# A change to a kernel

A Trainium2 kernel in raw Bass. Each change is traced through the code before it is run; then its result is given, and at the end why.

## The inputs

From the reference program:

~~~python
D_MODEL = 2048
BATCH = 1
SEQ = 256
DEPTH = 1
HEAD_DIM = 128
BRANCH_W = D_MODEL // 2
N_BRANCH = 3
NSA_HEADS = BRANCH_W // HEAD_DIM
NSA_KV_HEADS = NSA_HEADS // 4
NSA_GROUP = NSA_HEADS // NSA_KV_HEADS
CMP_BLOCK = 32
CMP_STRIDE = 16
SEL_BLOCK = 64
SEL_TOPK = 16
WINDOW = 512
Q_BLOCK = 128
SEL_QCHUNK = 16
SB_HEADS = BRANCH_W // HEAD_DIM
HG_DK = 128
HG_DV = 128
HG_HEADS = BRANCH_W // HG_DV
HG_CHUNK = 64
D_FF = 256 * ((8 * D_MODEL // 3 + 255) // 256)
CONV_W = 3
REL_BUCKETS = 32
REL_MAX_DIST = 128
EPS = 1e-6
NEG = -1e30
TINY = 1e-30
NSA_Q = NSA_HEADS * HEAD_DIM
NSA_KV = NSA_KV_HEADS * HEAD_DIM
NSA_GATE = 3 * NSA_HEADS
SB_W = SB_HEADS * HEAD_DIM
HG_KW = HG_HEADS * HG_DK
HG_VW = HG_HEADS * HG_DV
SPLIT_SIZES = (NSA_Q,) + (NSA_KV,) * 6 + (NSA_GATE,) + (SB_W,) * 3 + (HG_KW, HG_KW, HG_VW, HG_VW, N_BRANCH * D_MODEL)
IN_COLS = sum(SPLIT_SIZES)
N_HEADS = 4
BRANCH_WIDTH = N_HEADS * HEAD_DIM
N_BRANCHES = 4
DIFF_DIM = HEAD_DIM // 2
IDX_HEADS = 16
def setup_inputs(seed=0):
    out = dict(first_inputs(seed))
    for name, value in second_inputs(seed + 1).items():
        if name != "x":
            out[name + "_2"] = value
    return out
def setup_inputs(seed=0):
    import zlib
    import numpy as np
    out = dict(_drawn_inputs(seed))
    spreads = {}
    factors = {'norm_attn': 3.96,
     'nsa_q_gain': 8.0,
     'nsa_k_gain': 8.0,
     'cmp_pos': 8.0,
     'rel_bias': 7.347,
     'hg_norm_gain': 8.0,
     'norm_ffn': 4.158,
     'conv_b': 4.206,
     'diff_lq1_2': 64.0,
     'diff_lk1_2': 6.183,
     'diff_lq2_2': 42.048,
     'diff_lk2_2': 31.096,
     'diff_subln_w_2': 42.788,
     'norm_w_2': 3.713,
     'fox_b_f_2': 8.0}
    for name, (base, spread) in spreads.items():
        noise = np.random.default_rng([zlib.crc32(name.encode()), seed]).standard_normal(out[name].shape)
        drawn = base * np.exp(spread * noise) if base else spread * noise
        out[name] = jnp.asarray(drawn.astype(out[name].dtype))
    for name, factor in factors.items():
        out[name] = (out[name] * factor).astype(out[name].dtype)
    return out
~~~

## The kernel

This version passes the check below. Parts that the changes do not touch are left out, as marked.

~~~python
from contextlib import ExitStack
import math
import concourse.bass as bass
import numpy as np
from concourse import mybir
F32 = mybir.dt.float32
F32R = mybir.dt.float32r
I32 = mybir.dt.int32
ALU = mybir.AluOpType
ACT = mybir.ActivationFunctionType
AX = mybir.AxisListType.X
T = 256
P = 128
D = 2048
KT = D // P
HEADS = 8
KV = 2
# ... lines 18 to 31 left out
RING = 4
# ... lines 33 to 43 left out
N_HG = 32
N_CW = 4
WOVEN = (0, 1, 0, 0, 1, 0)
N_G = 16
N_Y = 8
N_O = 16
N_UP = 2 * FT
N_DN = FT
N_B = 57
N_Z = 16
N_Y2 = 4
# ... lines 55 to 58 left out
B_HG = B_SB2 + N_SB - N_SB1
B_G = B_HG + N_HG
B_G0 = B_G + 2 * N_G
B_Y = B_G0 + N_G
B_O = B_Y + 3 * N_Y
B_UP = B_O + N_O
B_DN = B_UP + N_UP
B_B = B_DN + N_DN
B_Z = B_B + N_B
B_G2 = B_Z + N_Z
B_Y2 = B_G2 + 4 * N_G
B_O2 = B_Y2 + 4 * N_Y2
N_BLOCKS = B_O2 + N_O
B_SUMS2 = B_G2 + 44
B_V0 = 16
V_GROUPS = (B_V0, B_HG - 8, B_HG - 4, B_HG + 16, B_HG + 20) + tuple(B_B + 8 + 12 * i for i in range(HEADS2))
N_VALUES = len(V_GROUPS)
V_GROUPS += tuple(range(B_G, B_Y, 4)) + tuple(range(B_G2, B_Y2, 4))
Y_GROUPS = tuple(range(B_Y, B_O, 4))
N_U = 4
# ... lines 79 to 86 left out
def use(n):
    v = 2 * sum(n >= g + 4 for g in V_GROUPS)
    if n < B_WOVEN + len(WOVEN):
        return n - v - WOVEN[:max(0, n - B_WOVEN)].count(0)
    n -= max(0, min(n - B_Y, 3 * N_Y)) + max(0, min(n - B_Y2, 4 * N_Y2))
    if n <= B_DN - 3 * N_Y:
        return n - v - N_CW
    return n - v - N_CW - N_DN
def stream_index(n):
    if isinstance(n, int) and B_WOVEN <= n < B_WOVEN + len(WOVEN):
        k = n - B_WOVEN
        return (B_WOVEN, B_SB2)[sum(WOVEN[:k])] if WOVEN[k] else B_CW + WOVEN[:k].count(0)
# ... lines 99 to 123 left out
def build(nc, wstream, xT_d, const_d, vec_d, tab_d, hot_d, out):
# ... lines 125 to 129 left out
    with ExitStack() as ctx:
# ... lines 131 to 141 left out
        def small(name, cols, dt=F32):
            t = at(name, [P, cols], top[0], dt)
            top[0] += (cols * 4 + 31) // 32 * 32
# ... lines 145 to 155 left out
        XV = [[at(f"XV{i}{j}", [P, 8, P], o_ar + a * TILE, F32R) for j, a in enumerate(two)] for i, two in enumerate(((8, 72), (12, 16)))]
# ... lines 157 to 170 left out
        ACTX = at("ACTX", [P, 2, FT, T], o_ar, F32R)
        ACTH, ACTL = ACTX[:, 0, :, :], ACTX[:, 1, :, :]
# ... lines 173 to 177 left out
        UX = [at(f"UX{i}", [P, KT + d, T], o_ar + a * TILE, F32R) for i, (a, d) in enumerate(zip((40, 24, 8), U_STEP))]
        UH = [u[:, 0:KT, :] for u in UX]
# ... lines 180 to 211 left out
        gps = [ctx.enter_context(nc.psum_tensor(f"gemm{i}", [P, 512], F32)) for i in range(2)]
        M = ctx.enter_context(nc.psum_tensor("mix", [P, 6, 512], F32))
        OUT_AT = (0, 1, 2, 4, 8, 12, KT)
        def token_half(h):
            return slice(h * P, h * P + P)
        sums = [M[:, b, 0:T] for b in (5, 5, 0, 5)]
        def early_bank(r, j):
            if r == 0:
                return gps[j % 8][:, :] if j % 8 < 2 else M[:, (1, 2, 3, 4, 0, 5)[j % 8 - 2], :]
            return gps[(use((0, B_UP, B_B)[r]) + j) % 2][:, :] if j % 6 < 2 else M[:, j % 6 - 1, :]
        def y_banks(u):
            return M[:, 2 * (u % 2):2 * (u % 2) + 2, :]
        def down_bank(c):
# ... lines 225 to 237 stand in the diff
            first = B_G + 16 * (k // 4) + 8 * (k % 4 // 2) + k % 2
            return slice(first, first + 8, 2) if B_G <= g < B_Y else slice(g, g + 4)
        def unit_tiles(view, u):
            return view[:, 8 * (u // 2) + u % 2:8 * (u // 2) + 8:2, :]
        def gate_bank(g, t):
            b = pair_of_group(g)
            return M[:, b + t, :] if b else gps[(use(g) + t) % 2][:, :]
        def turn_banks(q):
            return [gps[c][:, :] if q == 1 else M[:, (4 if q < 3 else 0) + c, :] for c in range(2)]
        def halves(bank):
            return bank.rearrange("p (c t) -> p t c", c=2)
        names = """gains_in ones_in const_in tab_in bias_rows bias_evac row_out bias_out
 sq_ready sq_sum acc_ready xg_ready xg_h xg_l f_taps hp_ready rstd_ready ss_ready ln_ready fin_out hh_ready h_ready
 fin_sq warm_zero hi_ready lo_ready hi_piece lo_piece x_high x_low gemm_done evac_done
# ... lines 252 to 258 left out
 o_h o_l y1_out y1_sum g_sig y2_out y2_sum mg_t mg_h mg_l x_back x_saved
# ... lines 260 to 264 left out
 head_sq sum_hi head_ss head_rstd""".split()
# ... lines 266 to 286 left out
        def blocks(eng, n0, count, body, step=None, per=0):
            loops = count // RING
            if loops > 1:
                with eng.Fori(0, loops) as it:
# ... lines 291 to 293 left out
                    for j in range(RING):
                        body(it * RING + (n0 + j), (n0 + j) % RING, it + (n0 + j) // RING, it * RING + j, j)
# ... lines 296 to 303 left out
            for j in range(done, count):
                body(n0 + j, (n0 + j) % RING, (n0 + j) // RING, j, j)
# ... lines 306 to 316 left out
        def x_done(group, name, i):
            return (s[group], i // 4 + 1) if i % 4 == 3 else (s[name], 3 * (i // 4) + i % 4 + 1)
# ... lines 319 to 345 left out
        def ks(m):
# ... lines 347 to 369 left out
        def _(sp):
# ... lines 371 to 391 left out
            def spill(layer, k):
                g = (B_G, B_G2)[layer] + 4 * k
                for t in range(2):
                    sp.wait_ge(s["evac_done"], use(g) + t + 1)
# ... lines 396 to 421 left out
            reloads(B_WOVEN + len(WOVEN) + 1, B_G)
            for n in range(B_G, B_G0 + 1):
                reload(n, n % RING, n // RING, 0, 0)
                if n > B_G and (n - B_G) % 4 == 0:
                    spill(0, (n - B_G) // 4 - 1)
# ... lines 427 to 432 left out
            for k, (a, b) in enumerate(zip(OUT_AT, OUT_AT[1:])):
# ... lines 434 to 438 left out
        def _(pool):
# ... lines 440 to 469 left out
            for k in range(4):
                beside(B_Y + 2 + k)
                gates_back(0, GL[:, :], k)
            for k in range(4):
                beside(B_Y + N_Y + k)
                if k == 0:
                    pool.wait_ge(s["y1_out"], N_U)
                gates_back(1, SCR[:, :], k)
            for k in range(4):
                beside(B_Y + 2 * N_Y + k)
                pool.dma_start(XT1[:, quarter(k), :], xT_d[:, quarter(k), :]).then_inc(s["x_back"], 16)
            for k in range(4):
                pool.wait_ge(s["evac_done"], use(B_O + 4 * k + 4))
# ... lines 483 to 491 left out
            for half, done in enumerate((8, 16)):
# ... lines 493 to 496 left out
            for k in range(3 * HEADS2):
# ... lines 498 to 500 left out
                elif k == 1:
                    pool.wait_ge(s["evac_done"], use(B_Z))
# ... lines 503 to 508 left out
            for i in range(-7, 4 * N_Y2 - 2):
# ... lines 510 to 520 left out
        def _(pe):
            def mm3(ps, w, mh, ml, slot, first, last, **kw):
                pe.matmul(ps, whi[slot][:, w], mh, start=first, stop=False, **kw)
                pe.matmul(ps, whi[slot][:, w], ml, start=False, stop=False, **kw)
                return pe.matmul(ps, wlo[slot][:, w], mh, start=False, stop=last, **kw)
            def mm2(bank, w, mh, mx, slot, first, last):
                def high():
                    return pe.matmul(bank.rearrange("p (c t) -> p c t", c=2), whi[slot][:, w], mx, start=first, stop=last)
                def low():
                    return pe.matmul(bank[:, 0:T], wlo[slot][:, w], mh, start=False, stop=False)
# ... lines 531 to 535 left out
            def cols(t):
                return slice(t * P, (t + 1) * P)
            def group(bank, ks, total, w, mh, mx, slot):
                def high(k):
                    return pe.matmul(bank.rearrange("p (c t) -> p c t", c=2), whi[slot][:, w(k)], mx(k), start=k == 0, stop=k == total - 1)
                def low(k):
                    return pe.matmul(bank[:, 0:T], wlo[slot][:, w(k)], mh(k), start=False, stop=False)
                ends = ks[-1] == total - 1
                ahead = [k for k in ks if k == 0] if ends else ks
                for k in ahead:
                    ins = high(k)
                for k in ks:
                    ins = low(k)
                for k in ks:
                    if k not in ahead:
                        ins = high(k)
                return ins
            def project(n0, count, mh, ml, fresh=None):
                u0 = use(n0)
                def body(n, slot, turn, i, j):
                    pe.wait_ge(s["lo_ready"], n + 1)
                    u, bank = u0 + i, (u0 + j) % 2
                    if not (isinstance(u, int) and u < 2):
                        pe.wait_ge(s["evac_done"], u - 1)
                    for q in range(4 if fresh else 1):
                        ks = range(4 * q, 4 * q + 4) if fresh else range(KT)
                        if fresh:
                            pe.wait_ge(fresh[0], fresh[1] + q + 1)
                        ins = group(gps[bank][:, :], ks, KT, cols, mh, ml, slot)
                    ins.then_inc(s["gemm_done"], 1)
                blocks(pe, n0, count, body)
            def values(n, fresh=None):
                g, slot = group_of(n), n % RING
                b, u = n - g, use(g)
# ... lines 570 to 574 left out
                if b == 0 and g == B_G + 8:
# ... lines 576 to 578 left out
                for t in range(2):
                    if b == 0 and bank_free(g, t):
                        pe.wait_ge(s["evac_done"], bank_free(g, t))
                    bank = gate_bank(g, t).rearrange("p (c f) -> p c f", c=4)
                    for k in range(4):
                        kk = 4 * b + k
                        xh, xl = HH[:, kk, cols(t)], HL[:, kk, cols(t)]
                        if t and B_HG < g < B_G:
# ... lines 587 to 595 left out
            def unit_block(ps, n, k0, total, xh, xl):
# ... lines 597 to 599 left out
                for t in range(2):
                    bank = ps[t].rearrange("p (c f) -> p c f", c=4)
                    for k in range(4):
                        h, l = xh(k0 + k, cols(t)), xl(k0 + k, cols(t))
                        pe.matmul(bank, h, wh[:, k], start=k0 + k == 0, stop=False)
                        pe.matmul(bank, l, wh[:, k], start=False, stop=False)
                        ins = pe.matmul(bank, h, wl[:, k], start=False, stop=k0 + k == total - 1)
                ins.then_inc(s["gemm_done"], 1)
            def merged_turn(sem, done, free, mg, u, banks):
                pe.wait_ge(sem, done)
                if free:
                    pe.wait_ge(s["mg_l"], free)
# ... lines 612 to 616 left out
            def turn1(u):
                merged_turn(s["y1_sum"], N_U + u + 1, u, MG1, u, [M[:, 4 + c, :] for c in range(2)])
            def turn2(q):
                merged_turn(s["y2_sum"], 2 * N_Y2 + q + 1, N_U + 1 if q == 2 else None, MG2, q, turn_banks(q))
            def branch(b):
                x = OX[b % 2]
                for i in range(N_Y):
                    n, u, h = B_Y + b * N_Y + i, i // 2, i % 2
                    unit = N_U * b + u
                    pe.wait_ge(s["lo_ready"], n + 1)
                    if h == 0 and unit >= 2:
                        pe.wait_ge(s["y1_out"], unit - 1)
                    unit_block([M[:, 2 * (u % 2) + t, :] for t in range(2)], n, 4 * h, 8, lambda k, w: x[:, k, w],
                               lambda k, w: x[:, 8 + k, w])
# ... lines 631 to 652 stand in the diff
                return HX[:, k::KT, :]
            def ux(r, k):
                return UX[r][:, k::U_STEP[r], :]
            at = [0]
            def advance(count, fresh=None):
                while count:
                    if group_of(at[0]) is not None:
                        values(at[0], fresh)
                        n = 1
                    else:
                        n = min(count, plain_end(at[0], N_BLOCKS) - at[0])
                        project(at[0], n, hk, xk, fresh=fresh)
                    at[0] += n
                    count -= n
# ... lines 667 to 676 left out
            def early(r, n0, began, count):
                for j in range(began, began + count):
                    n = n0 + j
# ... lines 680 to 684 left out
                    if j > (7 if r == 0 else 5):
                        pe.wait_ge(s["evac_done"], use(n0) + j - (7 if r == 0 else 5))
                    ins = group(early_bank(r, j), range(KT), KT, cols, lambda k: UH[r][:, k, :], lambda k: ux(r, k), n % RING)
# ... lines 688 to 696 left out
            def piece(n, q):
                pe.wait_ge(*piece_done("lo", n, q))
                if n:
                    ins = group(early_bank(0, n), range(4 * q, 4 * q + 4), KT, cols, lambda k: UH[0][:, k, :], lambda k: ux(0, k), n)
                for k in range(4 * q, 4 * q + 4) if n == 0 else ():
                    pe.wait_ge(*x_done("xg_l", "x_low", k))
                    ins = mm2(early_bank(0, n), cols(k), UH[0][:, k, :], ux(0, k), n, k == 0, k == KT - 1)
# ... lines 704 to 710 left out
            for h in range(2):
                pe.wait_ge(*half_done("lo", h))
                ins = group(early_bank(0, 3), range(8 * h, 8 * h + 8), KT, cols, lambda k: UH[0][:, k, :], lambda k: ux(0, k), 3)
# ... lines 714 to 721 left out
            n, u = N_NSA - 1, use(N_NSA - 1)
            pe.wait_ge(s["lo_ready"], n + 1)
            pe.wait_ge(s["evac_done"], u - 1)
            for k in range(KT):
                ins = pe.matmul(gps[u % 2][0:56, :].rearrange("p (c t) -> p c t", c=2), whi[n % RING][:, k * P:k * P + 56], xk(k),
# ... lines 727 to 739 left out
            for b in range(N_CW):
# ... lines 741 to 743 left out
                for i in range(BT):
                    l = (b % 2) * BT + i
                    h = M[0:64, 0, j * P:(j + 1) * P]
                    pe.matmul(h, blkX[:, j, l, :], whi[n % RING][:, cols(i)], start=l == 0, stop=False)
                    ins = pe.matmul(h, blkX[:, j, l, :], wlo[n % RING][:, cols(i)], start=False, stop=l == CMP_L - 1)
# ... lines 749 to 819 left out
            for h in range(HEADS):
# ... lines 821 to 825 left out
                for part in sb_parts(h):
                    pe.matmul(M[:, b, 0:SEG], negge[:, :], part, start=False, stop=False, skip_group_check=True)
# ... lines 828 to 832 left out
                    pe.wait_ge(s["sb_out"], h - 1)
                pe.matmul(M[:, b + 1, 0:T], A[:, 36 + h, 0:P], aa[:, 0:T], start=True, stop=False)
                pe.matmul(M[:, b + 1, P:T], A[:, 36 + h, P:T], aa[:, T:SEG], start=False, stop=True).then_inc(s["sb_o"], 1)
                advance(1)
            advance(B_G + 1 - at[0])
            pe.wait_ge(s["evac_done"], use(B_G))
            pe.wait_ge(s["sb_out"], HEADS)
            advance(1)
            for lv in range(8):
                if lv == 0:
# ... lines 843 to 848 stand in the diff
                    ins.then_inc(s["hg_d"], 1)
                else:
                    advance(HG_STEP)
                pe.wait_ge(s["hg_x2"], lv + 1)
                if lv:
                    pe.wait_ge(s["hg_a"], lv)
                for h in range(HEADS):
                    w = slice(h * P, h * P + P)
                    ins = pe.matmul(M[:, (4 if lv == 7 else 0) + h // 4, (h % 4) * P:(h % 4) * P + P], KS[:, w], QS[:, w],
                                    start=True, stop=True)
                ins.then_inc(s["hg_c"] if lv == 7 else s["hg_s"], 1)
            advance(2)
            pe.wait_ge(s["hg_a"], 8)
            pe.wait_ge(s["hg_cc"], 1)
            pe.wait_ge(s["evac_done"], use(B_G0) + 2)
            cross = tiles(16, 20)
            for h in range(HEADS):
                o, w = M[:, h // 2, (h % 2) * T:(h % 2) * T + T], slice(h * P, h * P + P)
                pe.matmul(o[:, 0:P], A[:, 60 + h, 0:P], AA0[:, w], start=True, stop=True)
# ... lines 868 to 874 stand in the diff
                ins = sum_parts(M[:, b, :], hg_hi[:, c], hg_lo[:, c])
            ins.then_inc(s["head_ss"], 1)
            advance(B_Y - at[0])
# ... lines 878 to 886 stand in the diff
            project(B_UP + EARLY[1] + 1, N_UP - EARLY[1] - 1, hk, xk)
            pe.wait_ge(s["f_lo"], FT - 2)
            def down(c, kk, k, slot, low, first=False, last=False):
                one = isinstance(k, int)
                if low:
                    mh = ACTH[:, k, :] if one else ACTH[:, bass.ds(k, 1), :].rearrange("p o t -> p (o t)")
                    return pe.matmul(down_bank(c)[:, 0:T], wlo[slot][:, cols(kk * 8 + c)], mh, start=False, stop=False)
                mx = ACTX[:, :, k, :] if one else ACTX[:, :, bass.ds(k, 1), :].rearrange("p a o t -> p a (o t)")
                return pe.matmul(halves_of(down_bank(c)), whi[slot][:, cols(kk * 8 + c)], mx, start=first, stop=last)
            def halves_of(bank):
# ... lines 897 to 904 left out
            for half in range(2):
                n0 = B_DN + half * (N_DN // 2)
                pe.wait_ge(s["lo_ready"], n0 + 1)
                for c in (2, 3, 4, 5, 6, 7, 0, 1) if half == 0 else range(8):
                    if half == 1:
                        pe.wait_ge(s["xd_done"], c + 1)
                    elif c == 0:
                        pe.wait_ge(s["evac_done"], use(B_DN))
                    for kk in range(2):
                        down(c, kk, kk, n0 % RING, False, first=kk == 0)
                for c in range(8):
                    for kk in range(2):
                        ins = down(c, kk, kk, n0 % RING, True)
                ins.then_inc(s["gemm_done"], 1)
                blocks(pe, n0 + 1, N_DN // 2 - 3, down_block)
                n1 = n0 + N_DN // 2 - 2
                pe.wait_ge(s["lo_ready"], n1 + 1)
                for b, c in ((0, 0), (0, 1), (0, 2), (0, 3), (1, 0), (0, 4), (1, 1), (0, 5), (1, 2), (0, 6), (1, 3), (0, 7),
                             (1, 4), (1, 5), (1, 6), (1, 7)):
                    if b and c == 0:
                        pe.wait_ge(s["lo_ready"], n1 + 2)
                        pe.wait_ge(s["f_lo"], FT)
                    for low in (True, False):
                        for kk in range(2):
                            ins = down(c, kk, FT - 4 + 2 * b + kk, (n1 + b) % RING, low, last=b == 1 and kk == 1)
                    if b == 0 and c == 7:
                        ins.then_inc(s["gemm_done"], 1)
                    if b and c < 7:
# ... lines 933 to 939 stand in the diff
            norm_sums(2)
            early(2, B_B, 3, EARLY[2] - 3)
            at[0] = B_B + EARLY[2]
            advance(4, (s["h_ready"], 8))
            advance(B_Z + 1 - at[0])
            pe.wait_ge(s["evac_done"], use(B_Z))
            advance(2)
            for t in range(2):
                ins = turn(M[:, 4, t * 32:t * 32 + 20], A[64:84, 56, t * P:t * P + P], 20, 64)
            ins.then_inc(s["fox_mm"], 1)
# ... lines 950 to 1018 left out
                pe.matmul(M[:, 3, P:T], v[:, P:T], pt[:, T:SEG], start=False, stop=True).then_inc(s["att_o"], 1)
            advance(B_Y2 - at[0])
            for i in range(4 * N_Y2):
                n = B_Y2 + i
                if i in (0, N_Y2):
                    pe.wait_ge(s["y_l"], 4 if i else 1)
                pe.wait_ge(s["lo_ready"], n + 1)
                if i >= 2:
                    pe.wait_ge(s["y2_out"], i - 1)
                k0 = 4 * (i // N_Y2)
                unit_block([M[:, 2 * (i % 2) + t, :] for t in range(2)], n, 0, 4, lambda k, w: YH[:, k0 + k, w],
# ... lines 1030 to 1036 stand in the diff
            n = N_BLOCKS - 1
            pe.wait_ge(s["lo_ready"], n + 1)
            for k in range(KT):
                ins = mm3(M[:, 0, 0:T], cols(k), HH[:, k, :], HL[:, k, :], n % RING, k == 0, k == KT - 1)
            ins.then_inc(s["gemm_done"], 1)
            pe.wait_ge(s["acc_ready"], 3)
            for h in range(2):
                sum_half(h, sqsum, True)
            for h in range(2):
                pe.wait_ge(s["fin_sq"], h + 1)
                sum_half(h, sqt, False).then_inc(s["ss_ready"], 1)
        @block.scalar
        def _(act):
# ... lines 1050 to 1061 left out
            def plain(n0, count, take=None):
                def body(n, slot, turn, i, j):
                    ahead(n, slot, turn)
                    if take:
                        take(n, (use(n0) + j) % 2, i, j, turn - (n0 + j) // RING)
                blocks(act, n0, count if n0 + count < N_BLOCKS else count - AHEAD, body)
                if n0 + count >= N_BLOCKS:
                    for j in range(count - AHEAD, count):
                        body(n0 + j, (n0 + j) % RING, (n0 + j) // RING, j, j)
            def to_scratch(n, bank, i, j, it):
                g = group_of(n)
                if n == g + 3:
                    act.wait_ge(s["evac_done"], use(g) + 2)
                    c = (g - B_G0) // 4
                    f(SCR[:, c * 1024:(c + 1) * 1024], SCR[:, c * 1024:(c + 1) * 1024], ACT.Sigmoid).then_inc(s["g0_sig"], 1)
            stages = ((0, B_G0, lambda i: None), (B_G0, B_Y, lambda i: to_scratch), (B_B, B_Y2, lambda i: None))
            at = [0]
            def advance(count):
                while count:
                    first, end, take = [x for x in stages if x[0] <= at[0] < x[1]][0]
                    n = min(count, end - at[0], 1 if first == B_G0 else count)
                    plain(at[0], n, take(at[0] - first))
                    at[0] += n
                    count -= n
# ... lines 1086 to 1093 left out
            def early_high(r, count, c):
                act.wait_ge(s["xg_ready"], count)
                f(UH[r][:, c, :], XG[r][:, c, :], ACT.Copy).then_inc(s["xg_h"], 1)
            def early(r, n0):
                for j in range(EARLY[r]):
                    if r or j > 3:
                        ahead(n0 + j, (n0 + j) % RING, (n0 + j) // RING)
# ... lines 1101 to 1106 left out
                act.wait_ge(s["evac_done"], use(n0 + EARLY[r]))
# ... lines 1108 to 1111 left out
            def x_high(i):
                f(UH[0][:, i, :], XT[:, i, :], ACT.Identity, scale=gain(0, i)).then_inc(x_done("xg_h", "x_high", i)[0], 1)
# ... lines 1114 to 1149 left out
            act.wait_ge(s["evac_done"], use(B_SB))
# ... lines 1151 to 1186 left out
            def nsa_exps(h):
                act.wait_ge(s["att_max"], h + 1)
                seg = [SE[:, 0:T], SE[:, SEG:SEG + T], SE[:, T:SEG], SE[:, SEG + T:768], sc[:, 0:15], sc[:, 16:23]]
                for i, e in enumerate(seg):
# ... lines 1191 to 1229 left out
            advance(B_G - at[0])
            act.wait_ge(s["evac_done"], use(B_G))
# ... lines 1232 to 1247 left out
                    f(qs(m), seconds(HF, m), ACT.Exp)
                f(KS, KS, ACT.Exp).then_inc(s["hg_x1"], 1)
            decays(0)
            act.wait_ge(s["hg_kq"], 1)
            f(diag_hi[:, :], SCR[:, 0:2048], ACT.Copy).then_inc(s["sum_hi"], 1)
            advance(HG_STEP)
            for lv in range(1, 8):
                advance(1)
                decays(lv)
                advance(HG_STEP - 1)
# ... lines 1258 to 1264 stand in the diff
                ins = f(heads_of(tiles(44, 52), t), o[:, :, t * P:t * P + P], ACT.Copy)
            me.mark(ins)
            advance(1)
# ... lines 1268 to 1274 stand in the diff
            advance(1)
            me.hold()
            f(tiles(36, 44), tiles(36, 44), ACT.Exp, scale=-0.5).then_inc(s["head_rstd"], 1)
            def operand(n):
                if n == 1:
                    act.wait_ge(s["o_l"], 1)
                if n == 2:
                    act.wait_ge(s["gemm_done"], B_Y + N_Y)
                o = (0, 20, 44)[n]
                f(OH[n % 2][:, :, :], A[:, o:o + 8, :], ACT.Copy).then_inc(s["o_h"], 1)
# ... lines 1285 to 1291 left out
            def turned_high(q):
                act.wait_ge(s["mg_t"], N_U + q + 1)
                for c, bank in enumerate(turn_banks(q)):
# ... lines 1295 to 1302 left out
            advance(B_Y - at[0])
            plain(B_Y, N_Y)
            operand(2)
            for i in range(N_Y):
                if i % 2 == 0:
                    gate(0, GL, (i // 2,))
                plain(B_Y + N_Y + i, 1)
            for i in range(N_Y):
# ... lines 1311 to 1314 left out
                plain(B_Y + 2 * N_Y + i, 1)
            unit_high(3)
            def xg_high(n, bank, i, j, it):
                act.wait_ge(s["xg_ready"], i + 1)
                f(pick_tile(UH[1], i), pick_tile(XG[1], i), ACT.Copy).then_inc(s["xg_h"], 1)
            plain(B_O, N_O - 1, xg_high)
            xg_high(B_UP - 1, 0, N_O - 1, 0, 0)
            plain(B_UP - 1, 1)
            def conv(n, bank, i, j):
                act.wait_ge(s["evac_done"], i + (use(B_UP) + 1))
# ... lines 1325 to 1331 left out
                if j % 2:
                    pair = half(i, j)
                    act.wait_ge(s["f_taps"], pair * 2 + 1)
                    f(fsig[(j // 2) % 2][:, :], cbuf[:, (j // 2) % 2, 0, :], ACT.Sigmoid).then_inc(s["f_exp"], 1)
                    if not (isinstance(pair, int) and pair < 1):
                        hi(pair - 1, (j // 2 + 1) % 2)
            def hi(pair, b):
                act.wait_ge(s["f_act"], pair + 1)
                dst = ACTH[:, pair, :] if isinstance(pair, int) else ACTH[:, bass.ds(pair, 1), :].rearrange("p o t -> p (o t)")
# ... lines 1341 to 1345 left out
            def up(n, slot, turn, i, j):
                ahead(n, slot, turn)
                conv(n, (use(B_UP) + j) % 2, i, j)
            for i in range(EARLY[1]):
                j = i % 4
                ahead(B_UP + i, (B_UP + i) % RING, (B_UP + i) // RING)
                if i == 0:
                    root(1)
                conv(B_UP + i, (use(B_UP) + i) % 2, i, j)
                if i in HIGH_AT[1]:
                    high(1, HIGH_AT[1].index(i))
            with act.Fori(EARLY[1] // 4, N_UP // 4) as it:
                pair_of[0] = it
                for j in range(4):
                    up(it * 4 + (B_UP + j), (B_UP + j) % RING, it + (B_UP + j) // RING, it * 4 + j, j)
# ... lines 1361 to 1371 left out
            plain(B_B - 1, 1)
            early(2, B_B)
            at[0] = B_B + EARLY[2]
# ... lines 1375 to 1400 left out
            def exps(i):
                act.wait_ge(s["att_max"], HEADS + i + 1)
                for c in range(2 if i // HEADS2 == 2 else 1):
                    e = SCR[:, 2048 + c * SEG:2048 + c * SEG + SEG]
                    for t, w in enumerate((slice(0, T), slice(T, SEG))):
# ... lines 1406 to 1409 left out
            for i in range(4 * HEADS2):
# ... lines 1411 to 1419 left out
                if i in (HEADS2 - 1, HEADS2):
                    act.wait_ge(s["evac_done"], use(B_G2))
# ... lines 1422 to 1442 left out
            plain(B_Y2, N_Y2)
            for i in range(N_Y2, 4 * N_Y2):
                n, k = i // N_Y2, i % N_Y2
# ... lines 1446 to 1448 left out
                if i < 4 * N_Y2 - 1:
                    plain(B_Y2 + i, 1)
            plain(B_O2 - 1, 1)
            turned_high(2)
            plain(B_O2, 1)
            turned_high(3)
            plain(B_O2 + 1, N_O - 1)
# ... lines 1456 to 1461 left out
        def _(dve):
# ... lines 1463 to 1478 left out
            def plain(n0, count, u0=0, take=None, per=0):
                def body(n, slot, turn, i, j):
                    if take:
                        loop[0] = turn - (n0 + j) // RING
                        take(n, u0, i, j)
                    ahead(n, slot, turn)
                blocks(dve, n0, count if n0 + count < N_BLOCKS else count - AHEAD, body, me, per)
                if n0 + count >= N_BLOCKS:
                    for j in range(count - AHEAD, count):
                        body(n0 + j, (n0 + j) % RING, (n0 + j) // RING, j, j)
# ... lines 1489 to 1491 left out
            def to_arena(dst0):
                def take(n, u0, i, j):
                    dve.wait_ge(s["gemm_done"], n + 1)
                    join(tile(i + dst0), gps[(u0 + j) % 2][:, :]).then_inc(s["evac_done"], 1)
                return take
            def woven(n, u0, i, j):
                k = n - B_WOVEN
                if WOVEN[k]:
                    dve.wait_ge(s["gemm_done"], n + 1)
                    join(tile(20 + N_SB1 - 1 + sum(WOVEN[:k])), gps[use(n) % 2][:, :]).then_inc(s["evac_done"], 1)
            def values(group, began):
                def take(n, u0, i, j):
                    if i + began < 3:
                        return
                    u, v = use(V_GROUPS[group]), V_ARENA[group]
                    for t in range(2):
                        if t == 0:
                            dve.wait_ge(s["v_half"], group + 1)
                        else:
                            dve.wait_ge(s["gemm_done"], n + 1)
                        bank, w = gps[(u + t) % 2], slice(t * P, t * P + P)
                        if group == 0:
# ... lines 1514 to 1517 left out
                        dve.tensor_copy(d, src).then_inc(s["evac_done"], 1)
                return take
            def to_gates(n, u0, i, j):
                dve.wait_ge(s["gemm_done"], n + 1)
                join(gates[0:56, :], gps[(u0 + j) % 2][0:56, :]).then_inc(s["evac_done"], 1)
            def gate_values(layer, k):
                def take(n, u0, i, j):
# ... lines 1525 to 1528 left out
                    for t in range(2):
# ... lines 1530 to 1539 left out
                        dve.tensor_copy(d, gate_bank(g, t)).then_inc(s["evac_done"], 1)
                return take
            def gate_stages(layer, first, count):
                return tuple((first + 4 * k, first + 4 * k + 4, lambda i, k=k: gate_values(layer, k)) for k in range(count))
            def value_stage(group):
                return (V_GROUPS[group], V_GROUPS[group] + 4, lambda i: values(group, i))
            stages = (value_stage(0), (N_NSA - 1, B_SB, lambda i: to_gates),
# ... lines 1547 to 1549 left out
                      value_stage(3), value_stage(4), (B_HG + 24, B_G, lambda i: to_arena(68 + i)),
                      value_stage(5), (B_B + 12, B_B + 20, lambda i: to_arena(12 + i)),
                      value_stage(6), (B_B + 24, B_B + 32, lambda i: to_arena(24 + i)),
                      value_stage(7), (B_B + 36, B_B + 44, lambda i: to_arena(36 + i)),
                      value_stage(8), (B_B + 48, B_Z, lambda i: to_arena(48 + i)), (B_Z, B_G2, lambda i: to_arena(58 + i))) + gate_stages(0, B_G, 3 * N_U) + gate_stages(1, B_G2, 4 * N_Y2)
            def advance(count):
                while count:
                    first, end, take = [x for x in stages if x[0] <= at[0] < x[1]][0]
                    n = min(count, end - at[0])
                    plain(at[0], n, use(at[0]), take(at[0] - first))
                    at[0] += n
                    count -= n
# ... lines 1562 to 1581 left out
            def early_low(r, count, c):
                dve.wait_ge(s["xg_h"], count)
                tt(pick_tiles(UL[r], c), pick_tiles(XG[r], c), pick_tiles(UH[r], c).bitcast(F32), ALU.subtract).then_inc(s["xg_l"], 1)
            def pick_tiles(view, c):
                return view[:, c, :] if isinstance(c, slice) else pick_tile(view, c)
            def early(r, n0, take):
                if r:
                    ahead(n0, n0 % RING, n0 // RING)
                if r == 2:
                    dve.wait_ge(s["sq_ready"], 6)
                    for i, a in enumerate((4, 2, 1)):
                        fold(SQ[2], a, i + 6)
                    ahead(n0 + 1, (n0 + 1) % RING, (n0 + 1) // RING)
                factor(r)
                for j in range(EARLY[r]):
                    dve.wait_ge(s["gemm_done"], n0 + j + 1)
                    d = A[:, early_tile(j) if r == 0 else j, :] if take is None else btile[j % 2][:, 0:T]
                    me.link(join(d, early_bank(r, j)))
                    tt(d, d, rstd[:, :], ALU.mult).then_inc(s["evac_done"], 1)
# ... lines 1601 to 1604 left out
                    elif j > (1 if r == 2 else 0):
                        ahead(n0 + j, (n0 + j) % RING, (n0 + j) // RING)
# ... lines 1607 to 1640 left out
            def x_low(i):
                dve.wait_ge(*x_done("xg_h", "x_high", i))
                stt(UL[0][:, i, :], XT[:, i, :], gain(0, i), UH[0][:, i, :].bitcast(F32), ALU.mult, ALU.subtract
                    ).then_inc(x_done("xg_l", "x_low", i)[0], 1)
# ... lines 1645 to 1728 left out
            for c, (t, k) in enumerate(((1, 1), (1, 2), (0, 1), (0, 2), (1, 0), (0, 0))):
# ... lines 1730 to 1738 left out
            pair = [x.rearrange("p (g n) -> p g n", g=KV) for x in (kc[:, 0:30], gl[:, 64:94])]
            stt(KB[:, :, 0:15], pair[0], vec[:, V_KG:V_KG + 1], pair[1], ALU.mult, ALU.mult).then_inc(s["cmp_ready"], 1)
# ... lines 1741 to 1760 left out
            for h in range(HEADS):
# ... lines 1762 to 1765 left out
                for i, e in enumerate(seg):
# ... lines 1767 to 1772 left out
            dve.wait_ge(s["evac_done"], use(B_HG))
# ... lines 1774 to 1796 left out
            advance(B_G + 1 - at[0])
# ... lines 1798 to 1802 left out
            def to_seam(lv):
# ... lines 1804 to 1807 left out
                else:
                    ins = tt(ks(m), seams(m), firsts(HF, m), ALU.subtract)
# ... lines 1810 to 1812 left out
            for lv in range(8):
# ... lines 1814 to 1832 left out
                else:
                    tt(ks(m), ks(m), firsts(HK, m), ALU.mult)
                    tt(qs(m), qs(m), seconds(HQ, m), ALU.mult).then_inc(s["hg_x2"], 1)
                    me.link(tt(seconds(HF, m), seconds(HF, m), seams(m), ALU.add))
                if lv == 0:
                    advance(1)
                    rest(SCRR[:, 0:2048], SCR[:, 0:2048], diag_hi[:, :], 2).then_inc(s["hg_kl"], 1)
                advance(HG_STEP - 1)
                if lv == 0:
                    dve.wait_ge(s["hg_d"], 1)
                    for aa, b in ((AA0, 2), (AA1, 4)):
                        ins = tt(by_head(aa), by_head(M[:, b:b + 2, :].rearrange("p a b -> p (a b)")),
# ... lines 1845 to 1853 stand in the diff
            tt(tiles(44, 52), tiles(44, 52), tiles(68, 76), ALU.mult).then_inc(s["hg_out"], 1)
            dve.wait_ge(s["hg_out"], 1)
            def operand(n):
                o = (0, 20, 44)[n]
                dve.wait_ge(s["o_h"], n + 1)
                tt(OL[n % 2][:, :, :], A[:, o:o + 8, :], OH[n % 2][:, :, :].bitcast(F32), ALU.subtract).then_inc(s["o_l"], 1)
            def product(y, out, total, unit, first, gate, mg, tmp):
                tt(mg if first else tmp, y, gate, ALU.mult).then_inc(out, 1)
                if not first:
                    dve.wait_ge(out, unit + 1)
                    tt(mg, mg, tmp, ALU.add).then_inc(total, 1)
            def gated1(b, u):
                unit, c = N_U * b + u, slice(u * 1024, (u + 1) * 1024)
                if b:
                    dve.wait_ge(s["g_sig"], unit - N_U + 1)
                dve.wait_ge(s["gemm_done"], B_Y + b * N_Y + 2 * u + 2)
                y = M[:, 2 * (u % 2):2 * (u % 2) + 2, :].rearrange("p a b -> p (a b)")
                product(y, s["y1_out"], s["y1_sum"], unit, b == 0, (SCR, GL, SCR)[b][:, c], MG1[:, c], tmp1[u % 2])
            def unit_low(u):
                dve.wait_ge(s["mg_h"], u + 1)
                tt(unit_tiles(HL, u), M[:, 4:6, :].rearrange("p b (a t) -> p (b a) t", a=2), unit_tiles(HH, u).bitcast(F32), ALU.subtract
                   ).then_inc(s["mg_l"], 1)
            def residual(r, x):
                def take(n, u0, i, j):
# ... lines 1878 to 1881 left out
                    bank = gps[(u0 + j) % 2]
                    me.link(tt(d, d, bank[:, T:2 * T], ALU.add))
                    tt(d, d, bank[:, 0:T], ALU.add).then_inc(s["evac_done"], 1)
                    dve.wait_ge(s["evac_done"], u0 + i + 1)
# ... lines 1886 to 1891 left out
            advance(B_Y - at[0])
            dve.wait_ge(s["g0_sig"], N_U)
            no_squares()
            for b in range(3):
                for i in range(N_Y):
# ... lines 1897 to 1900 left out
                    plain(B_Y + b * N_Y + i, 1)
# ... lines 1902 to 1906 left out
            def take_split(n, slot, turn, i, j):
                take(n, use(B_O), i, j)
                ahead(n, slot, turn)
                early_low(1, i + (4 + 1), i)
            blocks(dve, B_O, N_O - RING, take_split, me, 3)
            for i in range(N_O - RING, N_O - 1):
                n = B_O + i
                take_split(n, n % RING, n // RING, i, i)
            take(B_UP - 1, use(B_O), N_O - 1, N_O - 1)
            early_low(1, 4 + KT, N_O - 1)
            plain(B_UP - 1, 1)
            dve.wait_ge(s["x_saved"], 64)
            def taps(u, i, j, pair):
# ... lines 1920 to 1926 left out
                if j % 2:
                    b = (j // 2) % 2
                    e = fsig[b]
                    dve.wait_ge(s["f_exp"], pair + 1)
# ... lines 1931 to 1933 left out
                    if not (isinstance(pair, int) and pair < 1):
                        ffn_low(pair - 1, (j // 2 + 1) % 2)
            def ffn_low(pair, b):
                dve.wait_ge(s["f_hi"], pair + 1)
                h = ACTH[:, pair, :] if isinstance(pair, int) else ACTH[:, bass.ds(pair, 1), :].rearrange("p o t -> p (o t)")
                l = ACTL[:, pair, :] if isinstance(pair, int) else ACTL[:, bass.ds(pair, 1), :].rearrange("p o t -> p (o t)")
                tt(l, cbuf[:, b, 0, :], h.bitcast(F32), ALU.subtract).then_inc(s["f_lo"], 1)
            u0 = u = use(B_UP)
            early(1, B_UP, lambda i: taps(u + i, i, i % 4, i // 2))
            began = me.n
            with dve.Fori(EARLY[1] // 4, N_UP // 4) as it:
                me.it, me.per, me.n = it, 6, began - EARLY[1] // 4 * 6
                for j in range(4):
                    dve.wait_ge(s["gemm_done"], it * 4 + (B_UP + j + 1))
                    join(btile[j % 2][:, 0:T], gps[(u0 + j) % 2][:, :]).then_inc(s["evac_done"], 1)
                    ahead(it * 4 + (B_UP + j), (B_UP + j) % RING, it + (B_UP + j) // RING)
                    dve.wait_ge(s["evac_done"], it * 4 + (u + j + 1))
# ... lines 1951 to 1984 left out
            plain(B_B - 2, 1)
# ... lines 1986 to 1992 left out
            plain(B_B - 1, 1)
            early(2, B_B, None)
            at[0] = B_B + EARLY[2]
# ... lines 1996 to 2042 left out
            for r in range(TOPK // 8):
                for t, w in enumerate((slice(0, T), slice(T, SEG))):
                    ins = dve.max(top8[:, 8 * t:8 * t + 8], acc[:, w])
                me.link(ins)
                for t, w in enumerate((slice(0, T), slice(T, SEG))):
# ... lines 2048 to 2088 left out
            for i in range(4 * HEADS2):
# ... lines 2090 to 2094 left out
                for t, w in enumerate((slice(0, T), slice(T, SEG))):
                    ins = ts(E[:, w], E[:, w], st[:, 16 + t:17 + t], None, ALU.mult)
                if kind == 2:
                    me.link(ins)
                    for t, (a, b) in enumerate(((0, T), (T, SEG))):
# ... lines 2100 to 2132 left out
            def gated(i):
                n, c = i // N_Y2, slice((i % N_Y2) * 1024, (i % N_Y2 + 1) * 1024)
# ... lines 2135 to 2139 left out
            for i in range(3 * N_Y2):
                gated(i)
                plain(B_Y2 + i, 1)
            def turned_low(q):
                dve.wait_ge(s["mg_h"], N_U + q + 1)
                for c, bank in enumerate(turn_banks(q)):
                    k = 4 * q + 2 * c
                    ins = tt(HL[:, k:k + 2, :], bank.rearrange("p (a t) -> p a t", a=2), HH[:, k:k + 2, :].bitcast(F32), ALU.subtract)
                ins.then_inc(s["mg_l"], 1)
            for i in range(3 * N_Y2, 4 * N_Y2):
                gated(i)
                if i > 3 * N_Y2:
                    turned_low(i - 3 * N_Y2 - 1)
# ... lines 2153 to 2156 left out
            plain(B_O2, N_O, use(B_O2), residual(3, XT2), 3)
# ... lines 2158 to 2209 left out
def kernel(**inputs):
# ... lines 2211 to 2235 left out
    stream[B_DN:B_B] = (a["w_down"][0].reshape(FT // 2, 2, P, 2, 8, P).transpose(3, 0, 2, 1, 4, 5).reshape(N_DN, P, BLK))
    w = a["w_in_2"][0]
    n = put(B_B, w[:, 10240:11776])
# ... lines 2239 to 2248 left out
    def cols(at, v):
        v = v.reshape(-1, P).T
        vec[:, at:at + v.shape[1]] = v
    cols(V_ATTN, a["norm_attn"][0])
    cols(V_FFN, a["norm_ffn"][0])
    cols(V_N2, a["norm_w_2"][0])
    cols(V_FIN, a["final_norm_w_2"])
    cols(V_QG, a["nsa_q_gain"][0])
    cols(V_KG, a["nsa_k_gain"][0])
    cols(V_HG, a["hg_norm_gain"][0])
    cols(V_SUB, a["diff_subln_w_2"][0])
# ... lines 2260 to 2264 left out
    for i, name in enumerate(("diff_lq1_2", "diff_lk1_2", "diff_lq2_2", "diff_lk2_2")):
# ... lines 2266 to 2272 left out
    ins = {"wstream": stream, "xT": np.ascontiguousarray(a["x"][0].reshape(T, KT, P).transpose(2, 1, 0)),
           "consts": const, "vecs": vec, "tables": tab, "onehot": hot}
# ... lines 2275 to 2280 left out
~~~

## The check

Each version is built for the chip and then run in the instruction-level simulator with its race detector on. The run must end, and the outputs must be finite and agree with the reference within bounds. A version can fail by a data race, a semaphore race, a deadlock, NaN or inf, wrong values, a read of memory that it has not written, or a refusal by the build. The simulator fills memory that was never written with NaN and refuses most reads of bytes that still belong to an earlier tile. The race detector takes semaphore waits and drains, with what follows from them, as order. Queue order serves between TensorE's matmuls and transposes, except in the row-tile case below; on another engine it does not order a compute instruction's write after an earlier compute instruction's read, whatever the distance. It also counts as data races, when nothing orders them, two engines on one PSUM bank and 32-partition quadrant, reads included; two matmuls from different row tiles of one tiling mode into one bank and quadrant; and two Pool instructions in which different Q7 cores both read or both write the same 16 partitions, the cores being counted from each operand's start partition. A wait on an engine's compute instruction covers its earlier compute instructions. Most reads of SBUF or PSUM bytes last written under another tensor's name are refused, padding included.

## Change 1, to the kernel above

~~~diff
--- before.py
+++ after.py
@@ -225,13 +225,13 @@
             return gps[c][:, :] if c < 2 else M[:, c - 2, :]
         def pair_of_group(g):
             if B_G <= g < B_Y:
-                return (0, 0, 2, 0, 2, 0, 2, 0, 2, 0, 4, 0)[(g - B_G) // 4]
+                return (4, 0, 2, 0, 2, 0, 2, 0, 2, 0, 4, 0)[(g - B_G) // 4]
             return 4 * ((g - B_G2) // 4 % 2) if B_G2 <= g < B_Y2 else 0
         def bank_free(g, t):
             first = B_G if g < B_Y else B_G2
             before = [h for h in range(first, g, 4) if pair_of_group(h) == pair_of_group(g)]
             if not before:
-                return None if pair_of_group(g) else use(g) + t - 1
+                return None if pair_of_group(g) else use(first) + t - 1
             return use(before[-1]) + t + 1
         def gate_blocks(g):
             k = (g - B_G) // 4
@@ -631,22 +631,21 @@
                     if b == 2 and h == 0 and u:
                         turn1(u - 1)
             def pair(n0, sem, marks, mh, mx, between=None, after=None):
-                u0, k0 = use(n0), 0
+                u0 = use(n0)
                 pe.wait_ge(s["evac_done"], u0 - 1)
-                for count, k1 in marks:
+                for part, (count, ks) in enumerate(marks):
                     pe.wait_ge(sem, count)
                     for b in range(2):
-                        if k0 == 0:
+                        if part == 0:
                             pe.wait_ge(s["lo_ready"], n0 + b + 1)
                             pe.wait_ge(s["evac_done"], u0 + b - 1)
-                        ins = group(gps[(u0 + b) % 2][:, :], range(k0, k1), KT, cols, mh, mx, (n0 + b) % RING)
-                        if k1 == KT:
+                        ins = group(gps[(u0 + b) % 2][:, :], ks, KT, cols, mh, mx, (n0 + b) % RING)
+                        if part == len(marks) - 1:
                             ins.then_inc(s["gemm_done"], 1)
-                        if between and between[1] == k1 and b == 0:
+                        if between and between[1] == ks[-1] + 1 and b == 0:
                             norm_sums(between[0])
-                    if after and after[0] == k1:
-                        after[1]()
-                    k0 = k1
+                        if after and after[0] == (part, b):
+                            after[1]()
             def hk(k):
                 return HH[:, k, :]
             def xk(k):
@@ -843,6 +842,7 @@
                     advance(HG_STEP - 1)
                     advance(2)
                     pe.wait_ge(s["hg_kl"], 1)
+                    pe.wait_ge(s["evac_done"], use(B_G) + 2)
                     for b in range(4):
                         c = slice(b * 512, (b + 1) * 512)
                         ins = sum_parts(M[:, 2 + b, :], diag_hi[:, c], SCRR[:, c])
@@ -868,7 +868,7 @@
                 pe.matmul(o[:, P:T], A[:, 60 + h, 0:P], cross[:, w], start=True, stop=False)
                 ins = pe.matmul(o[:, P:T], A[:, 60 + h, P:T], AA1[:, w], start=False, stop=True)
             ins.then_inc(s["hg_o"], 1)
-            advance(2)
+            advance(4)
             pe.wait_ge(s["head_sq"], 3)
             for b in range(4):
                 c = slice(b * 512, (b + 1) * 512)
@@ -878,9 +878,9 @@
             for n in range(3):
                 pe.wait_ge(s["o_l"], n + 1)
                 branch(n)
-            pair(B_O, s["mg_l"], [(2, 8), (N_U, KT)], hk, xk, after=(8, lambda: turn1(3)))
+            pair(B_O, s["mg_l"], [(2, range(8)), (3, range(8, KT, 2)), (N_U, range(9, KT, 2))], hk, xk, after=((0, 0), lambda: turn1(3)))
             project(B_O + 2, N_O - 2, hk, xk)
-            pair(B_UP, s["xg_l"], [(4 + KT - 1, KT - 1), (4 + KT, KT)], lambda k: UH[1][:, k, :], lambda k: ux(1, k),
+            pair(B_UP, s["xg_l"], [(4 + KT - 1, range(KT - 1)), (4 + KT, range(KT - 1, KT))], lambda k: UH[1][:, k, :], lambda k: ux(1, k),
                  (1, KT - 1))
             early(1, B_UP, 2, EARLY[1] - 2)
             project(B_UP + EARLY[1], 1, hk, xk, fresh=(s["h_ready"], 4, 4))
@@ -933,7 +933,7 @@
                         ins.then_inc(s["dn_tile"], 1)
                 ins.then_inc(s["gemm_done"], 1)
             pe.wait_ge(s["xd_done"], 8 + 2)
-            pair(B_B, s["xg_l"], [(4 + KT + 2, 8), (4 + KT + 3, 12), (4 + KT + 4, 16)], lambda k: UH[2][:, k, :],
+            pair(B_B, s["xg_l"], [(4 + KT + 2, range(8)), (4 + KT + 3, range(8, 12)), (4 + KT + 4, range(12, KT))], lambda k: UH[2][:, k, :],
                  lambda k: ux(2, k))
             pe.wait_ge(s["xd_done"], 16)
             early(2, B_B, 2, 1)
@@ -1030,7 +1030,8 @@
                            lambda k, w: YL[:, k0 + k, w])
                 if i > 3 * N_Y2:
                     turn2(i - 3 * N_Y2 - 1)
-            pair(B_O2, s["mg_l"], [(N_U + i + 1, 4 * i + 4) for i in range(1, N_Y2)], hk, xk, after=(8, lambda: turn2(3)))
+            pair(B_O2, s["mg_l"], [(N_U + 2, range(8)), (N_U + 3, range(8, 12)), (N_U + 4, range(12, KT))], hk, xk,
+                 after=((0, 1), lambda: turn2(3)))
             project(B_O2 + 2, N_O - 3, hk, xk)
             def sum_half(h, squares, first):
                 return pe.matmul(M[:, 4 + h, 0:P], ones, squares[:, token_half(h)], start=first, stop=not first)
@@ -1258,7 +1259,7 @@
             act.wait_ge(s["hg_c"], 1)
             f(tiles(16, 20), M[:, 4:6, :].rearrange("p a b -> p (a b)"), ACT.Copy).then_inc(s["hg_cc"], 1)
             f(tiles(68, 76), tiles(68, 76), ACT.Sigmoid).then_inc(s["hg_ge"], 1)
-            advance(1)
+            advance(2)
             act.wait_ge(s["hg_o"], 1)
             for t in range(2):
                 o = M[:, 0:4, :].rearrange("p a b -> p (a b)").rearrange("p (h t) -> p h t", t=T)
@@ -1268,7 +1269,7 @@
             me.hold()
             f(tiles(36, 44), tiles(44, 52), ACT.Square)
             f(hg_hi[:, :], tiles(44, 52), ACT.Square).then_inc(s["sum_hi"], 1)
-            advance(2)
+            advance(3)
             act.wait_ge(s["head_ss"], 3)
             me.mark(f(tiles(36, 44), M[:, 0:4, :].rearrange("p a b -> p (a b)"), ACT.Ln,
                       bias=cst[:, C_EPS:C_EPS + 1], scale=1.0 / P))
@@ -1845,9 +1846,9 @@
                                  ident.unsqueeze(1).to_broadcast([P, HEADS, P]), ALU.mult)
                     ins.then_inc(s["hg_dd"], 1)
                     dve.wait_ge(s["hg_dd"], 1)
-            advance(3)
+            advance(4)
             rest(hg_lo[:, :], tiles(36, 44), hg_hi[:, :], 3).then_inc(s["head_sq"], 1)
-            advance(2)
+            advance(4)
             dve.wait_ge(s["hg_ge"], 1)
             dve.wait_ge(s["head_rstd"], 3)
             me.link(stt(tiles(44, 52), tiles(44, 52), vec[:, V_HG:V_HG + 1], tiles(36, 44), ALU.mult, ALU.mult))
~~~

### Trace

1. The hunks in order.
 - `pair_of_group`: group 0 of B_G..B_Y moves from the gps banks to M banks 4,5.
 - `bank_free`: with no predecessor on gps, the count is taken from `use(first)`.
 - `pair`: explicit index ranges per part; `after` keyed by `(part, b)`.
 - PE, level 0: a new wait for `evac_done` at `use(B_G) + 2`.
 - PE after `hg_o`: `advance(2)` becomes 4.
 - B_O: three parts, `turn1(3)` after (0, 0); B_UP, B_B and B_O2 rewritten in the new form.
 - ACT: `advance` 1 to 2 and 2 to 3. DVE: 3 to 4 and 2 to 4.

2. gps reuse. Group 1 (idx 4, counting from B_G) is now the first on gps. `use(B_G+4)` is `use(B_G) + 4 - 2` = `use(B_G) + 2`, since B_G is in V_GROUPS. Its bank `(use(g) + t) % 2` thus has the parity of `use(B_G) + t`. The previous user of that bank has evacuation index `use(B_G) + t - 2`, finished at count `use(B_G) + t - 1`. The new return is `use(first) + t - 1`, exactly that. Groups 3, 5, 7, 9 and 11 follow the previous gps group with `use(before[-1]) + t + 1`. In layer 2 the first group has g == first, so nothing changes there.

3. Can group 0 meet another user of M 4,5 afterwards? Level 0 writes `M[:, 2 + b, :]`, b = 0..3, so banks 2 to 5. The added wait `use(B_G) + 2` covers both group 0 copies. It comes after PE has run idx 0, idx 1, HG_STEP - 1 blocks and 2 more. `use(B_G0) + 2` (group 8, idx 35) is awaited after 8*HG_STEP + 5 blocks, which needs HG_STEP of at least 4, and 4 fits 48 blocks. PE has therefore issued idx 0..6. DVE reaches idx 3 in its level 0 `advance(1)` before `rest`, ahead of `wait_ge(s["hg_d"], 1)`. No cycle arises: DVE supplies the count before it needs `hg_d`.

4. Can group 0 meet an earlier user? `bank_free(B_G, t)` returns None, as `before` is empty and the pair is 4. The first block is issued in `advance(B_G + 1 - at[0])`, ahead of `wait_ge(s["sb_out"], HEADS)`. The preceding head loop uses `M[:, b, 0:SEG]` and `M[:, b + 1, 0:T]`. The guard `sb_out >= h - 1` implies two alternating pairs, hence four banks. The line that sets b is left out. If they are banks 0 to 3, group 0 is clear; if 2 to 5, the last head's reader would be unordered with it. The printed lines do not decide this, so it remains a risk and no finding.

5. Group 10 (idx 40) on M 4,5, now inside `advance(4)`. `before` is [group 0], so it waits for `use(B_G) + t + 1`, long met. Level 7 wrote M 4,5 (`hg_c`), and ACT's read ends in `hg_cc`, awaited by PE before the cross products. DVE's level 0 read of banks 2 to 5 precedes the later `hg_x2` increments that PE awaits. The head sums that follow use `M[:, b, :]`, b 0..3, disjoint from 4,5. The banks close.

6. Progress in the tail. Block counts with HG_STEP 4: PE has 37 blocks (idx 0..36) before `hg_o`. ACT has 35 after the levels, then 37 with the new `advance(2)`, so idx 36 needs only gemm idx 35 if `ahead(n)` prepares n + 3 in the slot of n - 1. The body of `ahead` is left out. DVE is taken as 35 after the levels (part of that loop is left out), then 39 with `advance(4)`.

7. PE then needs idx 37..40. Idx 40 needs ACT's and DVE's idx 37. ACT: `hg_o`, copies, idx 37, Square, `sum_hi`, then idx 38, 39, 40. Idx 35, before `hg_o`, waits for group 8's evacuation, which DVE makes at its own idx 35. ACT's idx 40 waits for PE's idx 39, whose operands came from idx 36. DVE's idx 36 waits for ACT's part, and ACT's `sum_hi` does not wait for DVE's `rest`. So `head_sq` and `head_ss` follow.

8. DVE's second `advance(4)` covers idx 39..42, before `head_rstd` and `hg_out`. Idx 39 waits for gemm idx 39, issued before PE's `head_sq` wait. DVE's idx 41 and 42 would want high parts of 44 and 45; ACT has passed idx 41 before its Exp, giving 44. In the old counts DVE idx 39 wanted 42, and ACT had given 42. So the passing code did not need ACT to advance after Exp. The shortfall is now one block, where there was none. `operand(1)` waits for `o_l`, and the lines calling it are left out. A deadlock there cannot be derived from the printed lines.

9. Group 9 is evacuated earlier by DVE, probably to SCR columns 1024 to 2047, as `to_scratch` suggests. Known earlier SCR readers include `rest(SCRR[:, 0:2048], SCR[:, 0:2048], ...)`, the `diag_hi` copy and PE's `sum_parts` on SCRR at level 0, long past. Whether `hg_lo` overlaps SCR is in lines left out.

10. `pair` at B_O. `unit_tiles` gives unit 0 tiles 0,2,4,6; unit 1 tiles 1,3,5,7; unit 2 tiles 8,10,12,14; unit 3 tiles 9,11,13,15. So `mg_l` 2 covers `range(8)`, 3 covers `range(8, KT, 2)`, 4 covers the odd rest. In `group` only k = 0 has start. The middle part ends at 14, so `ends` is false and highs precede lows. The last part ends at 15: lows first, then highs with stop at k = 15 as the final instruction. Each of 16 tiles is used once per block. The Trainium skill's PSUM page says the first matmul clears the bits over its bank; the two blocks sit in different gps banks, so the interleaving harms neither.

11. `turn1(3)` after (0, 0) precedes the wait for `mg_l` 4. It waits for `y1_sum` 8: branches 1 and 2 add four each, all their matmuls already issued. It also waits for `mg_l` 3, whose source `turn1(2)` was issued in branch 2 at u = 3. No gemm increment lies between the old and new position, so no engine loses a signal. M 4,5 are free by `mg_l` 3.

12. The other pairs: B_UP has `range(15)`, then tile 15, with `between[1] == ks[-1] + 1` true at 15. B_B and B_O2 keep counts 8, 12, 16, and `((0, 1), ...)` is the old place of `turn2(3)`. The last part is found by `len(marks) - 1`, once per block.

13. Weighing. No printed line yields a failure. The riskiest new access is group 0's start in M 4,5, closed afterwards by the `use(B_G) + 2` wait, while its order against the attention heads rests on an unprinted bank choice. Second is the one-block shortfall of step 8. A pass is the more likely forecast, with a bank race the chief alternative.

Verdict before the run: it passes the check (chance of passing: 63 in 100).

### Result

The version deadlocked.

~~~text
DeadlockException: Deadlock detected!
simulate(): machine quiescent with 56 timeline(s) still parked — deadlock:
  core 0 I-1146: parked on SemWait { wait: SyncWait { sync_type: semaphore, id: 213, ant_name: Some("att_logit"), wait_mode: sem_ge_imm, wait_value: Some(1), wait_reg: None }, receive_overhead_ns: 8 }
  core 0 I-12880: parked on SemWait { wait: SyncWait { sync_type: semaphore, id: 247, ant_name: Some("raw_in0"), wait_mode: sem_ge_imm, wait_value: Some(96), wait_reg: None }, receive_overhead_ns: 8 }
  core 0 I-14585: parked on SemWait { wait: SyncWait { sync_type: semaphore, id: 124, ant_name: Some("hi_ready"), wait_mode: sem_ge_imm, wait_value: Some(21), wait_reg: None }, receive_overhead_ns: 7 }
[cut]
~~~

## Trying a fix

The three printed waits, before the cut, are `att_logit` at least 1, `raw_in0` at least 96 and `hi_ready` at least 21. The last two likely belong to the load of block 20 and its high part: block 20 is slot 0's sixth load, 6 * 16 = 96. So the stream stops at block 16, which is `B_V0`, and the attention behind it never starts.

`values` also calls `bank_free` for the ordinary value groups. For g = 16, `first` is `B_G`, `before` is empty and `pair_of_group` gives 0. The changed return waits for `use(B_G) + t - 1`, evacuations of blocks far later in the same queue. Groups from `B_B` up wait for `use(B_G2) + t - 1` likewise. Steps 2 and 4 tried only gate groups.

Needed is `use(g)` below `first` and `use(first)` from it on; `min(first, g)` at this one return serves every caller.

~~~diff
--- before.py
+++ after.py
@@ -232,5 +232,5 @@
             before = [h for h in range(first, g, 4) if pair_of_group(h) == pair_of_group(g)]
             if not before:
-                return None if pair_of_group(g) else use(first) + t - 1
+                return None if pair_of_group(g) else use(min(first, g)) + t - 1
             return use(before[-1]) + t + 1
         def gate_blocks(g):
~~~

Groups 16, those around B_HG and those in B_B get back the count of the passing kernel, while the group at B_G + 4 keeps use(B_G) + t - 1, the true previous user of its gps bank. Two risks that the deadlock hid remain: group 0 in M banks 4,5 beside the last attention heads, whose bank choice is not printed, and the one block that DVE needs from ACT after Exp. Both outweigh any doubt about the patched line. Chance of passing: 77 in 100.

The patched version passed the check.

The run confirms the `min(first, g)` line: with it the whole change passes in the simulator; the patched version was not run on a chip. It cures the fault, gives up no part of the change and adds no wait to it. The two risks in the forecast, group 0's bank order and the block DVE needs from ACT, rest on left-out lines; this run met neither, and no run tested any hunk alone.

## Why change 1 failed

A semaphore target must be reachable by work that does not stand behind the wait itself. `use(first) + t - 1` is reachable for groups at or after `first`; for an earlier group it counts evacuations of blocks that PE has yet to issue. Before the change `use(g)` protected every caller. The rule comes from the code; a chip would hang too (not run), an unsatisfiable semaphore wait being a hang cause the Trainium skill's hang guide lists.

The trace in hindsight. Step 2 went wrong. It tested `use(first) + t - 1` only from B_G on and closed layer 2 with "g == first, so nothing changes there". It took `bank_free` to see only gate groups, though the printed `V_GROUPS` starts with B_V0 and holds B_HG and B_B groups, and `pair_of_group` gives them 0. The first gate group of layer 2 has g == first, but the groups at `B_B + 8 + 12 * i` also take `first` as B_G2, with a target in their future.

Steps 4 and 8 kept a bank race and a one-block shortfall as risks. Those lines stand unchanged in the patched version, and the simulator found neither there. Step 2's equality `use(B_G+4) = use(B_G) + 2` is right. Step 13's "No printed line yields a failure" is false: the printed `V_GROUPS`, `bank_free` and the wait in `values` yield this one.

To carry over. When a helper that computes a semaphore target is changed, as here from `use(g)` to a fixed `use(first)`, evaluate it for every group its callers pass, starting with the earliest, and check that the count can be reached before that wait.
